# A change to a kernel

A Trainium2 kernel in raw Bass. Each change is traced through the code before it is run; then its result is given, and at the end why.

## The inputs

From the reference program:

~~~python
D_MODEL = 1024
BATCH = 1
SEQ = 256
DEPTH = 1
HEAD_DIM = 128
N_HEADS_MOBA = 8
N_HEADS_GDN = 8
MOBA_WIDTH = N_HEADS_MOBA * HEAD_DIM
GDN_WIDTH = N_HEADS_GDN * HEAD_DIM
MOBA_BLOCK = 256
MOBA_TOPK = 3
MOBA_Q_CHUNK = 32
GDN_CHUNK = 64
CONV_WIDTH = 4
ROPE_THETA = 10000.0
D_FF = -(-8 * D_MODEL // (3 * 256)) * 256
PLE_DIM = 256
EPS = 1e-6
IN_SIZES = (MOBA_WIDTH, MOBA_WIDTH, MOBA_WIDTH, 3 * GDN_WIDTH, GDN_WIDTH,
            N_HEADS_GDN, N_HEADS_GDN, D_MODEL, D_MODEL)
IN_SPLITS = tuple(int(s) for s in np.cumsum(IN_SIZES)[:-1])
IN_WIDTH = int(sum(IN_SIZES))
DEPTH_2 = 2
GRID_W = 64
CTX_LEN = 256
N_MOD = 6
SSD_HEADS = 16
SSD_HEAD_DIM = 64
SSD_INNER = SSD_HEADS * SSD_HEAD_DIM
SSD_GROUPS = 4
SSD_STATE = 128
SSD_CONV = 5
SSD_CHUNK = 128
SSD_BC = SSD_GROUPS * SSD_STATE
SSD_CONV_DIM = SSD_INNER + 2 * SSD_BC
SSD_STATE_COLS = SSD_CONV_DIM + 2 * SSD_HEADS
CF_CH = 1024
CF_KERNEL = 31
AB_IN = SSD_INNER + SSD_STATE_COLS + 2 * CF_CH
HG_HEADS = 8
def setup_inputs(seed=0):
    out = dict(first_inputs(seed))
    for name, value in second_inputs(seed + 1).items():
        if name != "x":
            out[name + "_2"] = value
    return out
def setup_inputs(seed=0):
    import zlib
    import numpy as np
    out = dict(_drawn_inputs(seed))
    spreads = {}
    factors = {'ctx_2': 4.794,
     'c_ctx_2': 3.672,
     'ssd_conv_b_2': 8.0,
     'ssd_d_2': 7.697,
     'ssd_norm_g_2': 3.192,
     'cf_dw_b_2': 8.0,
     'cf_ln_g_2': 4.587,
     'cf_ln_b_2': 27.106,
     'hg_lb_2': 21.544,
     'hg_norm_g_2': 3.378}
    for name, (base, spread) in spreads.items():
        noise = np.random.default_rng([zlib.crc32(name.encode()), seed]).standard_normal(out[name].shape)
        drawn = base * np.exp(spread * noise) if base else spread * noise
        out[name] = jnp.asarray(drawn.astype(out[name].dtype))
    for name, factor in factors.items():
        out[name] = (out[name] * factor).astype(out[name].dtype)
    return out
~~~

## The kernel

This version passes the check below. Parts that the changes do not touch are left out, as marked.

~~~python
from contextlib import ExitStack, contextmanager
import numpy as np
import concourse.bass as bass
from concourse import mybir
F32 = mybir.dt.float32
I32 = mybir.dt.int32
ALU = mybir.AluOpType
ACT = mybir.ActivationFunctionType
AX = mybir.AxisListType
P = 128
D = 1024
DC = D // P
# ... lines 13 to 18 left out
SLOTS = 6
WIDE = 256
SLOT = 2048
S_HEADS, S_HD, S_GROUPS = 16, 64, 4
EXPERTS = 16
CHOICES = 2
CAP = 64
# ... lines 26 to 32 left out
def constant_table():
# ... lines 34 to 71 left out
    c["before"] = np.tile((k[None, :] < k[:, None]).astype(f).reshape(1, 16), (P, 1))
# ... lines 73 to 93 left out
def vector_plan():
    pieces, cols, tile, row = [], {}, 0, 0
    for name, n in VECTORS:
        cols[name] = []
        done = 0
# ... lines 99 to 132 left out
            def _(pool):
                self.clear(pool)
# ... lines 135 to 137 left out
def stage(nc, *names):
    held = ExitStack()
    sems = [held.enter_context(nc.semaphore(f"{n}_{PAST.stages % 2}")) for n in names]
    with nc.Block() as block:
        @block.gpsimd
        def _(pool):
            PAST.clear(pool)
        yield (block, *sems)
    PAST.replace(held, sems)
class Feed:
    def __init__(self, nc, hold):
        self.buf = hold(nc.sbuf_tensor("weights", [P, SLOTS, SLOT], F32))
        self.loaded = [hold(nc.semaphore(f"weights_loaded{s}")) for s in range(SLOTS)]
        self.plans = []
# ... lines 152 to 157 stand in the diff
    def load(self, sp, src, shift=0):
        slot = self.issued % SLOTS
        k, n = src.shape[1], src.shape[2]
        dst = self.buf[:, slot, 0:k * n].rearrange("p (k n) -> p k n", k=k)
        sp.dma_start(dst, src).then_inc(self.loaded[slot], 16)
        self.issued += 1
# ... lines 164 to 167 left out
        k, n = shape
        return self.buf[:, slot, 0:k * n].rearrange("p (k n) -> p k n", k=k)
    def first(self, sp, units):
# ... lines 171 to 178 stand in the diff
                if before:
                    before(sp, 0, j)
                sp.wait_ge(matmuls_done, done[j - SLOTS])
                self.load(sp, source(0, j))
        else:
            with sp.Fori(0, iterations - 1) as i:
                for j in range(per):
                    if before:
                        before(sp, i + 1, j)
                    back = j + per - SLOTS
                    if back < per:
                        sp.wait_ge(matmuls_done, i * per_iteration + done[back])
                    else:
                        sp.wait_ge(matmuls_done, (i + 1) * per_iteration + done[back - per])
                    self.load(sp, source(i + 1, j))
# ... lines 194 to 205 stand in the diff
                self.load(sp, source(0, j))
class Kit:
    def __init__(self, nc, hold):
# ... lines 209 to 212 left out
        self.bank = [hold(nc.psum_tensor(f"bank{b}", [P, 512], F32)) for b in range(8)]
        self.feed = Feed(nc, hold)
# ... lines 215 to 229 left out
    def c(self, name, rows=P):
        at, n = CONST_AT[name]
        if name in FIRST_BLOCK_ONLY:
            return self.const_first[0:rows, at - KEPT_WORDS:at - KEPT_WORDS + n]
        return self.const[0:rows, at:at + n]
    def col(self, name, k=0):
        at = COLS[name][k]
        return self.vec[:, at:at + 1]
    def cols(self, name, k, n):
        at = COLS[name][k]
        assert COLS[name][k + n - 1] == at + n - 1
        return self.vec[:, at:at + n]
def turn(kit, groups):
    nc = kit.nc
    with stage(nc, "turned", "copied_v", "copied_a") as (block, turned, copied_v, copied_a):
# ... lines 245 to 256 left out
        def _(dve):
            for n, (sources, dst) in list(enumerate(groups))[0::2]:
                dve.wait_ge(turned, n + 1)
                total = sum(s.shape[0] for s in sources)
                src = kit.bank[n % 4][0:dst.shape[0], 0:total]
                if len(dst.shape) == 3:
                    src = src.rearrange("p (a b) -> p a b", a=dst.shape[1])
                dve.tensor_copy(dst, src).then_inc(copied_v, 1)
        @block.scalar
        def _(act):
            for n, (sources, dst) in list(enumerate(groups))[1::2]:
                act.wait_ge(turned, n + 1)
                total = sum(s.shape[0] for s in sources)
                src = kit.bank[n % 4][0:dst.shape[0], 0:total]
                if len(dst.shape) == 3:
                    src = src.rearrange("p (a b) -> p a b", a=dst.shape[1])
                act.copy(dst, src).then_inc(copied_a, 1)
# ... lines 274 to 312 left out
def rmsnorm(kit, x, parts, tiles=DC, width=D, loads=None, prepare=None, root_bank=1, tail=False, whole=None, by_vector_last=(3, 7)):
    nc = kit.nc
    T = x.shape[2]
# ... lines 316 to 329 left out
                def _(sp):
                    loads(sp)
# ... lines 332 to 399 left out
def project_programs(kit, x, ktiles, T, widths, evacuate):
    feed = kit.feed
    done, n = [], 0
# ... lines 403 to 427 left out
def project_steps(kit, x, ktiles, T, widths, banks):
    feed = kit.feed
    done, n = [], 0
# ... lines 431 to 433 left out
    bank = lambda n: kit.bank[banks[n % len(banks)]][:, 0:T]
# ... lines 435 to 449 left out
def project(kit, x, ktiles, T, widths, evacuate, engine="vector", before=None):
# ... lines 451 to 453 left out
        def _(sp):
            if before:
                before(sp)
            sync(sp, ready)
        @block.tensor
        def _(pe):
            tensor(pe, ready, evacuated)
        if engine == "vector":
            @block.vector
            def _(dve):
                drain(dve, ready, evacuated, step)
        else:
            @block.scalar
            def _(act):
                drain(act, ready, evacuated, step)
def project_loop(kit, x, T, iterations, evacuate, beside, norm):
    nc = kit.nc
    feed = kit.feed
    per = 2 * SLOTS
    with stage(nc, "tiles_ready", "evacuated", *norm.SIGNALS) as (block, ready, evacuated, *norm_signals):
        norm.bind(*norm_signals)
        @block.sync
        def _(sp):
            feed.run(sp, ready, [2 * (j + 1) for j in range(SLOTS)], per)
        @block.tensor
        def _(pe):
            with pe.Fori(0, iterations) as i:
                n = 0
                for j in range(SLOTS):
                    unit = feed.arrive(pe, (DC, WIDE), rounds=i)
                    for m in range(2):
                        pe.wait_ge(evacuated, i * per + n + 1)
# ... lines 486 to 494 left out
        def _(dve):
            dve.sem_inc(evacuated, 4)
            norm.vector(dve)
            with dve.Fori(0, iterations) as i:
                for n in range(per):
                    dve.wait_ge(ready, i * per + n + 1)
                    evacuate(dve, i, n, kit.bank[n % 4][:, 0:T]).then_inc(evacuated, 1)
        @block.scalar
        def _(act):
            beside(act)
def project_down(kit, x, T, unit_ktiles, evacuate, engine="vector", before=None):
    nc = kit.nc
    feed = kit.feed
    units = len(unit_ktiles)
    with stage(nc, "units_used", "evacuated", "step") as (block, used, evacuated, step):
        @block.sync
        def _(sp):
            if before:
                before(sp)
            feed.run(sp, used, [u + 1 for u in range(units - 1)] + [units - 1 + DC])
        @block.tensor
        def _(pe):
            at, total = 0, sum(unit_ktiles)
            for u, kt in enumerate(unit_ktiles):
                unit = feed.arrive(pe, (kt, D))
                for m in range(DC):
# ... lines 521 to 523 left out
                    if u == units - 1:
                        last.then_inc(used, 1)
                if u < units - 1:
                    last.then_inc(used, 1)
                at += kt
        def drain(eng):
            s = Signal(step)
            for m in range(DC):
                eng.wait_ge(used, units + m)
# ... lines 533 to 535 left out
            def _(dve):
                drain(dve)
        else:
            @block.scalar
            def _(act):
                drain(act)
# ... lines 542 to 549 left out
            def _(act):
                act.activation(r[:, 0, 0:1], kit.c("ones")[:, 0:1], ACT.Sqrt)
                for n in range(pairs):
                    act.activation(sq[:, n, :], x(n), ACT.Square).then_inc(squared, 1)
                for n in range(pairs):
                    act.wait_ge(mean_ready, n + 1)
                    act.activation(r[:, n, :], r[:, n, :], ACT.Sqrt).then_inc(root_ready, 1)
# ... lines 557 to 591 left out
def softplus(kit, x, out, n):
    nc = kit.nc
    with ExitStack() as mem:
# ... lines 595 to 597 left out
        with stage(nc, "a", "exp_ready", "one_plus", "log_ready", "v") as (block, a, exp_ready, one_plus, log_ready, vsem):
            @block.scalar
            def _(act):
                act.activation(e[:, :], x, ACT.Abs).then_inc(a, 1)
                act.wait_ge(a, 1)
                act.activation(e[:, :], e[:, :], ACT.Exp, scale=-1.0).then_inc(exp_ready, 1)
                act.wait_ge(one_plus, 1)
                act.activation(w[:, :], u[:, :], ACT.Ln).then_inc(log_ready, 1)
            @block.vector
            def _(dve):
                v = Signal(vsem)
                dve.wait_ge(exp_ready, 1)
# ... lines 610 to 616 left out
def rope(kit, qk):
    nc = kit.nc
    with ExitStack() as mem:
# ... lines 620 to 623 left out
        with stage(nc, "swapped", "bank_read", "v") as (block, swapped, bank_read, vsem):
            @block.tensor
            def _(pe):
                for n in range(8):
                    if n >= 2:
                        pe.wait_ge(bank_read, n - 1)
                    pe.matmul(kit.bank[n % 2][:, :], kit.c("rot"), qk[:, 2 * n:2 * n + 2, :].rearrange("p a b -> p (a b)"),
                              start=True, stop=True).then_inc(swapped, 1)
# ... lines 632 to 645 left out
def moba(kit, qkv, v_tok, y):
    nc = kit.nc
    scale = HD ** -0.5
    with ExitStack() as mem:
# ... lines 650 to 652 left out
        with stage(nc, "scored", "maxed", "exped", "normed", "pt_ready", "pt_copied", "y_ready", "y_copied", "v") as (
# ... lines 654 to 723 left out
            def _(act):
# ... lines 725 to 731 left out
                def copy_output(h):
                    act.wait_ge(y_ready, h + 1)
                    act.copy(y[:, h, :], kit.bank[4 + h % 2][:, 0:SEQ]).then_inc(y_copied, 1)
# ... lines 735 to 741 left out
def conv_and_norm_beside_project(kit, x, weight, heads, pre, projection, keep):
    nc = kit.nc
    sync, tensor, bank, tiles = projection
# ... lines 745 to 747 left out
    with ExitStack() as mem:
# ... lines 749 to 751 left out
        with stage(nc, "tiles_ready", "evacuated", "conv_ready", "finished", "squared", "summed", "mean_ready", "root_ready",
# ... lines 753 to 755 left out
            def _(sp):
                sync(sp, ready)
            @block.tensor
            def _(pe):
                def total(p):
# ... lines 761 to 763 left out
                    pe.matmul(kit.bank[4 + p % 2][:, :], kit.c("ones"), sq[:, p % 2, :], start=True, stop=True).then_inc(summed, 1)
# ... lines 765 to 822 left out
def attention_beside_project(kit, qkv, vt, y, projection, finish):
    nc = kit.nc
    scale = HD ** -0.5
    sync, tensor, bank, tiles = projection
    SWAPS, GROUPS = 8, 4
    swap_of = lambda n: (n % 2) * 4 + n // 2
    with ExitStack() as mem:
# ... lines 830 to 836 left out
        with stage(nc, "tiles_ready", "evacuated", "swapped", "swap_read", "rotated", "v_turned", "v_copied", "scored", "maxed", "exped",
# ... lines 838 to 844 left out
            def _(sp):
                sync(sp, ready)
# ... lines 847 to 950 left out
            def _(act):
# ... lines 952 to 956 left out
                def copy_output(h):
                    act.wait_ge(y_ready, h + 1)
                    act.copy(y[:, h, :], kit.bank[4 + h % 2][:, 0:SEQ]).then_inc(y_copied, 1)
                for n in range(tiles):
                    act.wait_ge(ready, n + 1)
                    finish(act, n, bank(n)).then_inc(evacuated, 1)
                    if n >= 4 and n % 2 == 0 and n // 2 - 2 < HEADS:
# ... lines 964 to 970 stand in the diff
    for k in range(DC):
        for g in range(4):
            last = pe.matmul(bank[32 * g:32 * g + 32, at:at + P], kit.cond[:, k, :],
                             units[g // 2][:, k, (g % 2) * P:(g % 2 + 1) * P], start=k == 0, stop=k == DC - 1)
            if k == DC - 1 and g in (1, 3):
                last.then_inc(used, 1)
def gdn_scalars(kit, u, w_ba, bias, alog, mem):
# ... lines 978 to 981 left out
    sums = kit.bank[1][:, 0:16].rearrange("p (t n) -> p t n", t=2)
    totals = kit.bank[1][:, 16:24]
    cond, staged, chunks = kit.cond, kit.staged, MOD_CHUNKS[0]
    e, one, ln = [mem.enter_context(kit.sb(n, [P, 2, HEADS])) for n in ("sp_e", "sp_u", "sp_w")]
    with stage(nc, "cond_zeroed", "cond_ready", "used", "drained", "ba_ready", "beta_ready", "raw_ready", "abs_ready", "e_ready", "one_plus", "log_ready",
               "g_ready", "sums_ready", "copied", "exp_ready", "v") as (
            block, cond_zeroed, cond_ready, used, drained, ba_ready, beta_ready, raw_ready, abs_ready, e_ready, one_plus, log_ready, g_ready, sums_ready,
            copied, exp_ready, vsem):
        @block.sync
        def _(sp):
            kit.feed.run(sp, used, [j + 1 for j in range(2 * len(chunks))])
        @block.tensor
        def _(pe):
            kit.wait_small(pe)
            for t in range(2):
                for k in range(DC):
                    last = pe.matmul(b0[:, t, :], u[:, k, t * P:(t + 1) * P], w_ba[:, k, :], start=k == 0, stop=k == DC - 1)
# ... lines 999 to 1010 stand in the diff
            act.activation(cond[:, :, 0], kit.cols("c_ctx_2", 0, 8), ACT.Silu).then_inc(cond_ready, 1)
            act.activation(cond[:, :, 1], kit.cols("c_2", 0, 8), ACT.Silu).then_inc(cond_ready, 1)
            act.wait_ge(ba_ready, 1)
# ... lines 1014 to 1016 left out
            act.wait_ge(abs_ready, 1)
            act.activation(e[:, :, :], e[:, :, :], ACT.Exp, scale=-1.0).then_inc(e_ready, 1)
# ... lines 1019 to 1031 stand in the diff
            dve.memset(cond[:, :, :], 0.0).then_inc(cond_zeroed, 1)
            kit.wait_small(dve)
            dve.wait_ge(beta_ready, 1)
# ... lines 1035 to 1043 left out
            dve.scalar_tensor_tensor(g[:, :, :], raw[:, :, :], -1.0, alog[:, :].unsqueeze(1).broadcast_to([P, 2, 8]),
                                     ALU.mult, ALU.mult).then_inc(g_ready, 1)
            dve.wait_ge(sums_ready, 1)
            v.link(dve, dve.tensor_copy(gc[:, :, :], sums))
            dve.tensor_tensor(kdec[:, 0, :], totals, gc[:, 0, :], ALU.subtract).then_inc(copied, 1)
# ... lines 1049 to 1055 stand in the diff
    kT = lambda h, t: qkv[:, 8 + h0 + h, t * P:(t + 1) * P]
    q4 = lambda t: qkv[:, h0:h0 + 4, t * P:(t + 1) * P]
    k4 = lambda t: qkv[:, 8 + h0:12 + h0, t * P:(t + 1) * P]
    v1 = lambda h, t: qkv[:, 16 + h0 + h, t * P:(t + 1) * P]
    four = lambda ap: ap.rearrange("p (h n) -> p h n", h=4)
    with ExitStack() as mem:
        new = lambda name, n: mem.enter_context(kit.sb(name, [P, n, 4, P]))
        ktok, vtok = new("k_tok", 2), new("v_tok4", 2)
        at, attn = new("a_t", 2), new("attn_t", 2)
        flat = lambda ap: ap.rearrange("p h n -> p (h n)")
        turn(kit, [([kT(h, t) for h in range(4)], flat(ktok[:, t])) for t in range(2)]
             + [([v1(h, t) for h in range(4)], flat(vtok[:, t])) for t in range(2)])
        with ExitStack() as mem2:
# ... lines 1069 to 1076 stand in the diff
                        for h in range(4):
                            pe.matmul(kit.bank[t][:, h * P:(h + 1) * P], g[:, t, h0 + h:h0 + h + 1].broadcast_to([P, P]),
                                      kit.c("tri_f"), start=True, stop=True)
                        for h in range(4):
                            last = pe.matmul(kit.bank[2 + t][:, h * P:(h + 1) * P],
                                             beta[:, t, h0 + h:h0 + h + 1].broadcast_to([P, P]), kit.c("ident"),
                                             start=True, stop=True)
                        last.then_inc(rows_ready, 1)
# ... lines 1085 to 1087 left out
                    for t in range(2):
                        pe.wait_ge(kb_ready, t + 1)
                        for h in range(4):
# ... lines 1091 to 1096 stand in the diff
                    for t in range(2):
                        dve.wait_ge(rows_ready, t + 1)
                        for h in range(4):
                            ins = dve.scalar_tensor_tensor(dec[:, t, h, :], kit.bank[t][:, h * P:(h + 1) * P],
                                                           gc[:, t, h0 + h:h0 + h + 1], kit.c("neg_f"), ALU.subtract, ALU.add)
                            ins.then_inc(args_ready, 1)
                        dve.tensor_tensor(kb[:, t], k4(t), four(kit.bank[2 + t][:, :]), ALU.mult).then_inc(kb_ready, 1)
                        col = (lambda s: s[:, t, h0:h0 + 4].unsqueeze(2).broadcast_to([P, 4, P]))
                        v.by(dve.tensor_tensor(vtok[:, t], vtok[:, t], col(beta), ALU.mult))
                        v.by(dve.tensor_tensor(ktok[:, t], ktok[:, t], col(kdec if t == 0 else kbe), ALU.mult))
                    dve.wait_ge(exp_ready, 2)
                    v.by(dve.tensor_tensor(qe[:, 0], q4(1), eg[:, 0], ALU.mult))
                    dve.wait_ge(exp_ready, 3)
                    for t in range(2):
                        dve.wait_ge(products_ready, t + 1)
# ... lines 1112 to 1114 left out
                def _(act):
                    act.wait_ge(args_ready, 4)
                    act.activation(dec[:, 0], dec[:, 0], ACT.Exp).then_inc(exp_ready, 1)
# ... lines 1118 to 1123 stand in the diff
                block, masked, p_ready, p_copied, ed_ready, e_done, d_done, mod_used, mod_drained):
            bank_of = lambda b: kit.bank[6 + (b // 4 - chunks[0] // 4)]
            @block.sync
            def _(sp):
                kit.feed.run(sp, mod_used, [j + 1 for j in range(2 * len(chunks))])
            @block.tensor
            def _(pe):
                def below(level, t):
# ... lines 1132 to 1134 left out
                        pe.wait_ge(p_copied, n - 1)
                        pe.wait_ge(d_done, n - 1)
                    for h in range(4):
# ... lines 1138 to 1148 stand in the diff
                    if level in (3, 5) and later:
                        b = later.pop(0)
                        modulation_chunk(kit, pe, mod_used, b, bank_of(b))
# ... lines 1152 to 1174 left out
            def _(act):
                for level in range(7):
                    for t in range(2):
# ... lines 1178 to 1181 left out
                        act.copy(pm[:, t], four(kit.bank[t][:, :])).then_inc(p_copied, 1)
                act.wait_ge(mod_used, 2 * len(chunks))
                for q in sorted({b // 4 for b in chunks}):
                    at = [(b % 4) * P for b in chunks if b // 4 == q]
                    act.copy(kit.staged[:, q, at[0]:at[-1] + P], bank_of(4 * q)[:, at[0]:at[-1] + P]).then_inc(mod_drained, 1)
# ... lines 1187 to 1203 left out
        with stage(nc, "u_ready", "w_ready", "s_ready", "n_ready", "o_ready", "a_copied", "v_copied") as (
# ... lines 1205 to 1231 left out
            def _(act):
                act.wait_ge(u_ready, 1)
                act.copy(vn0, four(kit.bank[0][:, :])).then_inc(a_copied, 1)
                act.wait_ge(n_ready, 1)
                act.copy(vn1, four(kit.bank[3][:, :])).then_inc(a_copied, 1)
                act.wait_ge(o_ready, 1)
                act.copy(out[:, h0:h0 + 2, :], kit.bank[4][:, :].rearrange("p (a b) -> p a b", a=2)).then_inc(a_copied, 1)
            @block.vector
            def _(dve):
                dve.wait_ge(w_ready, 1)
                dve.tensor_scalar(nw, four(kit.bank[1][:, :]), -1.0, None, ALU.mult).then_inc(v_copied, 1)
                dve.wait_ge(s_ready, 1)
                dve.tensor_copy(s1, four(kit.bank[2][:, :])).then_inc(v_copied, 1)
                dve.wait_ge(o_ready, 1)
                dve.tensor_copy(out[:, h0 + 2:h0 + 4, :], kit.bank[5][:, :].rearrange("p (a b) -> p a b", a=2)).then_inc(v_copied, 1)
def gated_hidden(kit, x, T, widths, hidden, zero, norm):
    nc = kit.nc
    feed = kit.feed
    done, m = [], 0
# ... lines 1251 to 1259 left out
            def _(pool):
                pool.memset(zero, 0.0).then_inc(zeroed, 1)
                pool.wait_ge(zeroed, 1)
                for r in range(MOST_ROWS // P):
                    pool.dma_start(kit.token_rows[r * P:(r + 1) * P, :], zero).then_inc(kit.rows_zeroed, 16)
                pool.wait_ge(kit.rows_zeroed, 16 * (MOST_ROWS // P))
            @block.sync
            def _(sp):
                feed.run(sp, pair_ready, done)
# ... lines 1269 to 1286 left out
            def _(act):
                for n in range(done[-1]):
                    act.wait_ge(pair_ready, n + 1)
                    if n >= 2:
                        act.wait_ge(hidden_ready, n - 1)
                    act.activation(sg[:, n % 2, :], kit.bank[n % 2][:, 0:T], ACT.Silu).then_inc(silu_ready, 1)
            @block.vector
            def _(dve):
                norm.vector(dve)
                for n in range(done[-1]):
                    dve.wait_ge(silu_ready, n + 1)
                    dve.tensor_tensor(hidden[:, n, :], sg[:, n % 2, :], kit.bank[2 + n % 2][:, 0:T], ALU.mult).then_inc(hidden_ready, 1)
# ... lines 1299 to 1311 left out
        def _(sp):
            sp.dma_start(kit.const[:, 0:FIRST_CONST], const[:, 0:FIRST_CONST]).then_inc(const_loaded, 16)
            sp.dma_start(x[:, :, :], inp["x"][0].rearrange("(t p) d -> p t d", p=P)).then_inc(x_loaded, 16)
            kit.feed.first(sp, range(2))
            sp.wait_ge(const_loaded, 16)
            sp.wait_ge(x_loaded, 16)
        @block.vector
        def _(dve):
            dve.memset(rows[:, :, :], 0.0).then_inc(rows_zeroed, 1)
        @block.scalar
        def _(act):
            act.wait_ge(rows_zeroed, 1)
            act.dma_start(rows[row:row + count, tile, :], rows_of(name, inp[name])[first:first + count]).then_inc(gain_loaded, 16)
            act.wait_ge(gain_loaded, 16)
# ... lines 1326 to 1353 left out
            def _(act):
                act.dma_start(raw[:, :, :], src.rearrange("(t p) d -> p t d", p=P)).then_inc(loaded, 16)
                act.wait_ge(loaded, 16)
        turn(kit, [([raw[:, t, (c + j) * P:(c + j + 1) * P] for j in range(2) for t in range(2)], out(c))
                   for c in range(0, tiles, 2)])
def vector_only(kit, program):
    with stage(kit.nc, "v") as (block, vsem):
        @block.vector
        def _(dve):
            program(dve, Signal(vsem))
def first_block(kit, inp, h, mem0, zg, rest, rest_turned):
    nc = kit.nc
    pair = lambda ap: ap.rearrange("p a b -> p (a b)")
    with ExitStack() as mem:
# ... lines 1368 to 1372 left out
        ob = new("o_b", DC)
        with ExitStack() as m2:
            qkv = m2.enter_context(kit.sb("qkv_b", [P, 24, SEQ]))
            project_loop(kit, ux, SEQ, 2, lambda e, i, n, ps: e.tensor_scalar(
                qkv[:, bass.ds(i * 12 + n, 1), :].rearrange("p a b -> p (a b)"), ps, 1.0, None, ALU.mult), rest[1], norm)
            rest_turned()
            with ExitStack() as m3:
                qkv_a = m3.enter_context(kit.sb("qkv_a", [P, 24, SEQ]))
                conv_and_norm_beside_project(kit, qkv, lambda tap, c: kit.col("conv_w", tap * 24 + c),
                                             lambda p: pair(qkv[:, 2 * p:2 * p + 2, :]), [HD ** -0.5] * 4 + [1.0] * 4,
                                             project_steps(kit, ux, DC, SEQ, [WIDE] * 13, (0, 1, 2, 3)),
                                             lambda act, n, ps: act.copy(qkv_a[:, n, :], ps) if n < 24 else act.activation(zg[:, n - 24, :], ps, ACT.Silu))
                vt = m3.enter_context(kit.sb("v_tokens", [P, 2, D]))
                attention_beside_project(kit, qkv_a, vt, ya, project_steps(kit, ux, DC, SEQ, [WIDE] * 11, (6, 7)),
                                         lambda act, n, ps: act.activation(zg[:, n + 2, :], ps, ACT.Silu if n < 6 else ACT.Sigmoid))
# ... lines 1388 to 1394 stand in the diff
            merged = m2.enter_context(kit.sb("merged", [P, DC, SEQ]))
            tmp = m2.enter_context(kit.sb("gated_b", [P, 2, SEQ]))
            project(kit, lambda k: ya[:, k, :], DC, SEQ, [WIDE] * 4,
# ... lines 1398 to 1401 left out
            project(kit, lambda k: ob[:, k, :], DC, SEQ, [WIDE] * 4, add_b)
# ... lines 1403 to 1405 left out
        with ExitStack() as m2:
            hidden = m2.enter_context(kit.sb("ffn_hidden", [P, FF_TILES, SEQ]))
            gated_hidden(kit, ux, SEQ, [WIDE] * 11, hidden, ob[:, 0:4, :].rearrange("p c t -> p (c t)"), norm)
            project_down(kit, lambda k: hidden[:, k, :], SEQ, [2] * 11, lambda e, s, m, ps: e.tensor_copy(ya[:, m, :], ps))
        rmsnorm(kit, ya, [(slice(0, SEQ), lambda c: h[:, c, :], lambda c: kit.col("ln_post_ffn", c), None, lambda c: h[:, c, :])])
        with ExitStack() as m2:
            pt = m2.enter_context(kit.sb("p_turned", [P, 2, SEQ]))
            load_turned(kit, inp["p"][0, 0], lambda c: pair(pt[:, c:c + 2, :]), 2, "p")
            project(kit, lambda k: pt[:, k, :], 2, SEQ, [1024], lambda e, s, n, ps: e.tensor_copy(ob[:, n, :], ps))
            rmsnorm(kit, ob, [(slice(0, SEQ), lambda c: ya[:, c, :], lambda c: kit.col("ln_ple", c), None, None)])
# ... lines 1416 to 1431 left out
    for chunks in MOD_CHUNKS:
# ... lines 1433 to 1442 left out
AB_Z, AB_XBC, AB_DT, AB_V, AB_G, AB_END = 0, 1024, 3072, 3104, 4128, 5152
# ... lines 1444 to 1452 left out
    rows, at = (4 * P, 4 * P * (j // 2)) if j < 4 else (2 * P, 2 * P * (j - 4))
# ... lines 1454 to 1456 left out
def plan_second(feed, inp):
# ... lines 1458 to 1460 left out
    units = even_units(ab, kpn(inp["mod_w_2"][1]))
# ... lines 1462 to 1471 left out
def modulation_columns(kit, staged, mod, layer):
    base = kit.cols("mod_b_2", layer * 48, 48).rearrange("p (q b g) -> p q b g", q=3, g=4)
    with stage(kit.nc, "turned", "v") as (block, turned, vsem):
        @block.tensor
        def _(pe):
            for q in range(3):
                for b in range(4):
                    last = pe.transpose(kit.bank[q][:, b * P:(b + 1) * P], staged[:, q, b * P:(b + 1) * P], kit.c("ident"))
                last.then_inc(turned, 1)
        @block.vector
        def _(dve):
            for q in range(3):
                dve.wait_ge(turned, q + 1)
                for who in range(2):
                    dve.tensor_tensor(mod[:, 16 * q:16 * q + 16, who].rearrange("p (b g) -> p b g", g=4),
                                      kit.bank[q][:, :].rearrange("p (b g n) -> p b g n", b=4, g=4)[:, :, :, who], base[:, q], ALU.add).then_inc(vsem, 1)
# ... lines 1488 to 1502 left out
def even_units(ab, mod_w):
    units = [ab[:, :, base + WIDE * j:base + WIDE * (j + 1)] for j in range(4) for base in (AB_G, AB_V)]
    for i in range(EVEN_PAIRS):
        at = AB_XBC + WIDE * i if i < 8 else AB_Z + WIDE * (i - 8)
        units += [ab[:, :, at:at + WIDE]] + [mod_w[:, :, WIDE * j:WIDE * (j + 1)] for j in (2 * i, 2 * i + 1)]
    return units
def even_projections(kit, hn, line, xbc, z, acc, cond, mod, norm):
    nc = kit.nc
    feed = kit.feed
# ... lines 1512 to 1529 left out
    with ExitStack() as mem:
        sg = mem.enter_context(kit.sb("gate_sigmoid", [P, 3, T2]))
        conv31 = mem.enter_context(kit.sb("conv31_sum", [P, DC, (GRID_W + PAD) * ROWS + LAT_AT]))
        staged = mem.enter_context(kit.sb("mod_staged", [P, 512]))
# ... lines 1534 to 1537 left out
        with stage(nc, "made", "freed_a", "freed_v", "conv31_ready", "conv_ready", "finished", "staged_copied", "turned", "summed", "mean_ready",
# ... lines 1539 to 1544 left out
            def _(pool):
                pool.memset(line[:, :, :], 0.0).then_inc(line_zeroed, 1)
            @block.sync
            def _(sp):
                feed.run(sp, made_sem, released)
            @block.tensor
            def _(pe):
# ... lines 1552 to 1568 left out
                def modulate(b):
                    units = [feed.arrive(pe, (DC, WIDE)) for _ in range(2)]
# ... lines 1571 to 1609 left out
            def _(dve):
# ... lines 1611 to 1642 left out
                base = kit.cols("mod_b_2", 48, 48).rearrange("p (q b g) -> p q b g", q=3, g=4)
# ... lines 1644 to 1689 left out
            def _(act):
# ... lines 1691 to 1700 left out
                for i in range(EVEN_PAIRS):
                    for m in (2 * i, 2 * i + 1):
                        act.wait_ge(made_sem, made.after(("side", m)))
                        if m < 16:
                            act.copy(xbc[:, m, :], side_tile(m)[:, :]).then_inc(freed_a, 1)
                        else:
                            act.activation(z[:, m - 16, :], side_tile(m)[:, :], ACT.Silu).then_inc(freed_a, 1)
                    if i % 4 == 3:
# ... lines 1709 to 1711 left out
                        act.copy(staged[:, :], kit.bank[4 + i // 4][:, :]).then_inc(staged_copied, 1)
# ... lines 1713 to 1728 left out
def ssd(kit, inp, hn, xbc, z, out, spare):
    nc = kit.nc
    NT = T2 // P
    with ExitStack() as mem:
        y = hn.rearrange("p c t -> p (c t)").rearrange("p (t d) -> p t d", t=NT)
        with ExitStack() as m2:
# ... lines 1735 to 1741 left out
            with ExitStack() as m3:
# ... lines 1743 to 1759 left out
                    def _(act):
                        kit.wait_small(act)
                        act.activation(alog[:, :], alog[:, :], ACT.Exp).then_inc(a_ready, 1)
                    @block.vector
                    def _(dve):
                        dve.wait_ge(quartered, 1)
                        dve.tensor_copy(quarters[:, :], kit.bank[1][:, :]).then_inc(quarters_copied, 1)
                        dve.wait_ge(dt_ready, 1)
                        dve.tensor_tensor(dt[:, :, :], pdt, bias[:, :].unsqueeze(1).broadcast_to([P, NT, 32]), ALU.add).then_inc(vsem, 1)
                softplus(kit, flat(dt[:, :, :]), flat(dt[:, :, :]), NT * 32)
                with stage(nc, "la_ready", "sums_ready", "copied", "finished", "v") as (block, la_ready, sums_ready, copied, finished, vsem):
# ... lines 1771 to 1773 left out
                    def _(dve):
# ... lines 1775 to 1777 left out
                        dve.wait_ge(sums_ready, 1)
# ... lines 1779 to 1784 left out
                    def _(pe):
                        pe.wait_ge(la_ready, 1)
                        pe.matmul(flat(pt), kit.c("ones"), flat(la[:, :, :]), start=True, stop=True)
                        for t in range(NT):
                            pe.matmul(ps[:, t, 0:16], kit.c("tri_f"), la[:, t, 0:16], start=True, stop=True)
                            last = pe.matmul(ps[:, t, 16:32], kit.c("tri_r"), la[:, t, 16:32], start=True, stop=True)
                        last.then_inc(sums_ready, 1)
                    @block.scalar
                    def _(act):
                        act.wait_ge(copied, 1)
                        act.activation(eac[:, :, :], acum[:, :, :], ACT.Exp).then_inc(finished, 1)
                        act.activation(toend[:, :, :], toend[:, :, :], ACT.Exp).then_inc(finished, 1)
                        act.activation(etot[:, :, :], etot[:, :, :], ACT.Exp).then_inc(finished, 1)
            by_head = lambda ap: ap.rearrange("p (h q) -> p h q", q=S_HD)
            spread = lambda ap, n: ap.unsqueeze(2).broadcast_to([P, n, S_HD])
            with ExitStack() as m3:
# ... lines 1801 to 1803 left out
                with stage(nc, "cb_ready", "cb_copied", "rows_ready", "args_ready", "exp_ready", "m_ready", "xdt_ready",
# ... lines 1805 to 1808 left out
                    def _(pe):
                        def prepare(q):
# ... lines 1811 to 1815 left out
                            for d in range(2):
                                if q >= 2:
                                    pe.wait_ge(args_ready, 2 * (q - 2) + d + 1)
# ... lines 1819 to 1823 left out
                                last.then_inc(rows_ready, 1)
# ... lines 1825 to 1840 left out
                    def _(dve):
                        def args(q):
                            t, g = steps[q]
                            for d in range(2):
                                dve.wait_ge(rows_ready, 2 * q + d + 1)
# ... lines 1846 to 1851 left out
                                ins.then_inc(args_ready, 1)
                        args(0)
                        for q, (t, g) in enumerate(steps):
# ... lines 1855 to 1861 left out
                            for d in range(2):
                                dve.wait_ge(exp_ready, 2 * q + d + 1)
# ... lines 1864 to 1868 left out
                    def _(act):
                        def exps(q):
# ... lines 1871 to 1873 left out
                            act.copy(cb[:, q % 2, :], kit.bank[q % 2][:, 0:P]).then_inc(cb_copied, 1)
# ... lines 1875 to 1952 left out
def even_output(kit, y, xbc, z, so, cf, residual, loads):
    nc = kit.nc
    feed = kit.feed
    FOURTH = T2 // 4
    tiles, HALF = 2 * DC, DC // 2
    with ExitStack() as mem:
        sq = mem.enter_context(kit.sb("squares", [P, DC, T2]))
        rstd = mem.enter_context(kit.sb("rstd", [P, FOURTH]))
        with stage(nc, "turned", "skipped", "gated", "squared", "summed", "mean_ready", "root_ready", "inverted", "spread", "scaled", "ready", "evacuated", "v") as (
# ... lines 1962 to 1965 left out
            def _(sp):
                sp.wait_ge(gated, DC)
                loads(sp)
                feed.run(sp, ready, [2 * j + 2 for j in range(tiles // 2)])
            @block.tensor
            def _(pe):
# ... lines 1972 to 1986 left out
                def sums():
# ... lines 1988 to 2012 left out
            def _(act):
                act.activation(rstd[:, 0:1], kit.c("ones")[:, 0:1], ACT.Sqrt)
                for c in range(DC):
                    act.wait_ge(gated, c + 1)
                    act.activation(sq[:, c, :], so[:, c, :], ACT.Square).then_inc(squared, 1)
                act.wait_ge(mean_ready, 1)
                act.activation(rstd[:, :], rstd[:, :], ACT.Sqrt).then_inc(root_ready, 1)
# ... lines 2020 to 2050 left out
def route(kit, inp, hn, T, share, tokens, places_of, over_rows, norm):
    nc = kit.nc
    NT = T // P
    with ExitStack() as mem:
# ... lines 2055 to 2073 left out
            v.by(dve.tensor_tensor(ge[:, 0:G], ge[:, 0:G], table("before"), ALU.mult))
# ... lines 2075 to 2103 left out
            def _(act):
                norm.scalar(act)
                act.wait_ge(scored, 1)
                act.activation(score[:, :, :], ps, ACT.Sigmoid).then_inc(sigmoid_ready, 1)
                for n, (t, c) in enumerate(groups):
                    act.wait_ge(turned, n + 1)
                    act.copy(tokens[:, t, c * P:(c + 4) * P], kit.bank[2 + n % 4][:, :]).then_inc(copied, 1)
# ... lines 2111 to 2132 left out
        with stage(nc, "counted", "v") as (block, counted, vsem):
            before = kit.bank[0][:, 0:NT * 16].rearrange("p (t n) -> p t n", t=NT)
# ... lines 2135 to 2137 left out
            def _(pe):
                for t in range(NT):
                    last = pe.matmul(total, kit.c("ones"), chosen[:, t, :], start=t == 0, stop=t == NT - 1)
                for t in range(NT):
                    for s in range(t + 1):
                        last = pe.matmul(before[:, t, :], kit.c("ones") if s < t else kit.c("tri_f"), chosen[:, s, :], start=s == 0, stop=s == t)
                last.then_inc(counted, 1)
# ... lines 2145 to 2158 left out
                v.by(dve.tensor_tensor_scan(upto[:, :], kit.c("ones")[:, 0:16], start[:, :], 0.0, ALU.mult, ALU.add))
# ... lines 2160 to 2181 left out
def experts(kit, T, table, share, tokens, add, inp, layer, places_of, ahead, spare):
    nc = kit.nc
    feed = kit.feed
# ... lines 2185 to 2188 left out
    weights, places, start, upto, _, _, _ = share
    most = EXPERTS + max(1, (CHOICES * T - 1) // CAP)
# ... lines 2191 to 2236 left out
            def _(pool):
                pool.wait_ge(kit.rows_zeroed, 16 * (MOST_ROWS // P))
                for which_row in range(2):
                    for t in range(NT):
                        pool.indirect_dma_start(rows[:, :], bass.IndirectOffsetOnAxis(ap=places_of[:, which_row, t:t + 1], axis=0),
                                                tokens[:, t, :], None).then_inc(rows_written, 16)
# ... lines 2243 to 2439 left out
    feed = kit.feed
# ... lines 2441 to 2746 left out
def hgrn2(kit, x2, hn, out, norm):
    nc = kit.nc
    feed = kit.feed
    C = 64
    NCH = SEQ // C
# ... lines 2752 to 2754 left out
    with ExitStack() as mem:
# ... lines 2756 to 2772 left out
        chunks = lambda ap: ap.rearrange("p (c t) -> p c t", c=NCH)
        with stage(nc, "tile_ready", "evacuated", "shifted", "lower_exp", "f_ready", "log_ready", "rel_ready", "exp_ready",
# ... lines 2775 to 2788 left out
            def _(sp):
                feed.run(sp, tile_ready, [4, 8, 12, 16])
                feed.run(sp, tile_ready, [VBLOCKS + 6 * j + n for j in range(4) for n in (4, 5, 6)]
                         + [VBLOCKS + 24 + 2 * j for j in range(1, 5)])
            @block.vector
            def _(dve):
# ... lines 2795 to 2815 left out
                def sums(n):
# ... lines 2817 to 2963 left out
            def _(pe):
# ... lines 2965 to 2977 left out
                units = {}
# ... lines 2979 to 3130 left out
            def _(sp):
                sp.dma_start(out_dram[0].rearrange("(t p) d -> p t d", p=P), rows[:, :, :]).then_inc(stored, 16)
                sp.wait_ge(stored, 16)
def build(nc, inp, const, out):
    with ExitStack() as mem:
        kit = Kit(nc, mem.enter_context)
# ... lines 3137 to 3149 left out
        kit.small = {name: tensor for name, (tensor, _) in small.items()}
        x2 = mem.enter_context(kit.sb("x_both", [P, DC, 2 * SEQ]))
        h = x2[:, :, SEQ:2 * SEQ]
        kit.cond = mem.enter_context(kit.sb("cond", [P, DC, 32]))
        kit.mod = mem.enter_context(kit.sb("mod", [P, 48, 2]))
# ... lines 3155 to 3188 left out
~~~

## The check

Each version is built for the chip and then run in the instruction-level simulator with its race detector on. The run must end, and the outputs must be finite and agree with the reference within bounds. A version can fail by a data race, a semaphore race, a deadlock, NaN or inf, wrong values, a read of memory that it has not written, or a refusal by the build. The simulator fills memory that was never written with NaN and refuses most reads of bytes that still belong to an earlier tile.

## Change 1, to the kernel above

~~~diff
--- before.py
+++ after.py
@@ -152,6 +152,7 @@
         self.at = 0
         self.issued = 0
         self.taken = 0
+        self.left = SLOTS
     def plan(self, iterations, per, source):
         assert iterations == 1 or per % SLOTS == 0
         self.plans.append((iterations, per, source))
@@ -171,8 +172,10 @@
         _, per, source = self.plans[0]
         for j in units:
             self.load(sp, source(0, j))
-    def run(self, sp, matmuls_done, done, per_iteration=0, before=None):
+    def run(self, sp, matmuls_done, done, per_iteration=0, before=None, most_ahead=SLOTS):
         iterations, per, source = self.plans[self.at]
+        for j in range(self.left, min(SLOTS, per)):
+            self.load(sp, source(0, j))
         base = self.issued - min(SLOTS, per)
         if iterations == 1:
             for j in range(SLOTS, per):
@@ -194,12 +197,14 @@
             self.issued += per * (iterations - 2)
         def used_up(back):
             sp.wait_ge(matmuls_done, (back // per) * per_iteration + done[back % per])
-        self.run_ahead(sp, self.issued - base, used_up)
-    def run_ahead(self, sp, units, used_up):
+        self.run_ahead(sp, self.issued - base, used_up, most_ahead)
+    def run_ahead(self, sp, units, used_up, most=SLOTS):
         self.at += 1
+        self.left = SLOTS
         if self.at < len(self.plans):
             _, per, source = self.plans[self.at]
-            for j in range(min(SLOTS, per)):
+            self.left = min(SLOTS, per, most)
+            for j in range(self.left):
                 if units + j >= SLOTS:
                     assert units + j - SLOTS < units
                     used_up(units + j - SLOTS)
@@ -964,7 +969,7 @@
                         exps(n // 2 - 2)
                     if n >= 7 and n % 2 == 1 and (n - 7) // 2 < HEADS:
                         copy_output((n - 7) // 2)
-MOD_CHUNKS = ((0, 1, 2, 3, 4), (5, 6, 7, 8), (9, 10, 11))
+MOD_CHUNKS = ((0, 1), (2, 3), (4, 5, 6), (7, 8), (9, 10, 11))
 def modulation_chunk(kit, pe, used, b, bank):
     units = [kit.feed.arrive(pe, (DC, WIDE)) for _ in range(2)]
     at = (b % 4) * P
@@ -999,12 +1004,11 @@
             last.then_inc(ba_ready, 1)
             pe.wait_ge(cond_ready, 2)
             for b in chunks:
-                if b == chunks[-1]:
-                    pe.wait_ge(g_ready, 1)
-                    pe.matmul(totals, kit.c("ones"), g[:, 0, :], start=True, stop=True)
-                    pe.matmul(sums[:, 0, :], kit.c("tri_f"), g[:, 0, :], start=True, stop=True)
-                    pe.matmul(sums[:, 1, :], kit.c("tri_f"), g[:, 1, :], start=True, stop=True).then_inc(sums_ready, 1)
-                modulation_chunk(kit, pe, used, b, kit.bank[4 + b // 4])
+                modulation_chunk(kit, pe, used, b, kit.bank[4])
+            pe.wait_ge(g_ready, 1)
+            pe.matmul(totals, kit.c("ones"), g[:, 0, :], start=True, stop=True)
+            pe.matmul(sums[:, 0, :], kit.c("tri_f"), g[:, 0, :], start=True, stop=True)
+            pe.matmul(sums[:, 1, :], kit.c("tri_f"), g[:, 1, :], start=True, stop=True).then_inc(sums_ready, 1)
         @block.scalar
         def _(act):
             act.wait_ge(cond_zeroed, 1)
@@ -1019,13 +1023,11 @@
             act.activation(alog[:, :], alog[:, :], ACT.Exp).then_inc(e_ready, 1)
             act.wait_ge(one_plus, 1)
             act.activation(ln[:, :, :], one[:, :, :], ACT.Ln).then_inc(log_ready, 1)
+            act.wait_ge(used, 2 * len(chunks))
+            act.copy(staged[:, 0, 0:2 * P], kit.bank[4][:, 0:2 * P]).then_inc(drained, 1)
             act.wait_ge(copied, 1)
             act.activation(egc[:, :, :], gc[:, :, :], ACT.Exp).then_inc(exp_ready, 1)
             act.activation(kdec[:, 0, :], kdec[:, 0, :], ACT.Exp).then_inc(exp_ready, 1)
-            act.wait_ge(used, 8)
-            act.copy(staged[:, 0, :], kit.bank[4][:, :]).then_inc(drained, 1)
-            act.wait_ge(used, 10)
-            act.copy(staged[:, 1, 0:P], kit.bank[5][:, 0:P]).then_inc(drained, 1)
         @block.vector
         def _(dve):
             v = Signal(vsem)
@@ -1049,7 +1051,7 @@
             dve.wait_ge(exp_ready, 1)
             v.by(dve.tensor_tensor(kbe[:, :, :], beta[:, :, :], egc[:, :, :], ALU.mult))
     return beta, g, gc, kbe, kdec
-def gdn_group(kit, h0, qkv, scal, out, chunks):
+def gdn_group(kit, h0, qkv, scal, out, first_chunks, chunks):
     nc = kit.nc
     beta, g, gc, kbe, kdec = scal
     qT = lambda h, t: qkv[:, h0 + h, t * P:(t + 1) * P]
@@ -1069,8 +1071,12 @@
             new2 = lambda name, n: mem2.enter_context(kit.sb(name, [P, n, 4, P]))
             qe = new("q_decayed", 1)
             dec, kb, eg = new2("decay_t", 2), new2("k_beta_t", 2), new2("exp_rows", 1)
-            with stage(nc, "rows_ready", "args_ready", "exp_ready", "kb_ready", "products_ready", "v", "qe_sem") as (
-                    block, rows_ready, args_ready, exp_ready, kb_ready, products_ready, vsem, qe_sem):
+            with stage(nc, "rows_ready", "args_ready", "exp_ready", "kb_ready", "products_ready", "v", "mod_used", "mod_drained") as (
+                    block, rows_ready, args_ready, exp_ready, kb_ready, products_ready, vsem, mod_used, mod_drained):
+                first_bank_of = lambda b: kit.bank[2 + (b // 4 - first_chunks[0] // 4)]
+                @block.sync
+                def _(sp):
+                    kit.feed.run(sp, mod_used, [j + 1 for j in range(2 * len(first_chunks))], most_ahead=SLOTS - 2 * len(first_chunks))
                 @block.tensor
                 def _(pe):
                     for t in range(2):
@@ -1091,6 +1097,8 @@
                             last = pe.matmul(kit.bank[6 + t][:, h * P:(h + 1) * P], kT(h, t), kb[:, t, h, :],
                                              start=True, stop=True)
                         last.then_inc(products_ready, 1)
+                    for b in first_chunks:
+                        modulation_chunk(kit, pe, mod_used, b, first_bank_of(b))
                 @block.vector
                 def _(dve):
                     v = Signal(vsem)
@@ -1118,6 +1126,10 @@
                     act.wait_ge(args_ready, 8)
                     act.activation(eg[:, 0], four(kit.bank[1][:, :]), ACT.Exp).then_inc(exp_ready, 1)
                     act.activation(dec[:, 1], dec[:, 1], ACT.Exp).then_inc(exp_ready, 1)
+                    for b in first_chunks:
+                        act.wait_ge(mod_used, 2 * (b - first_chunks[0]) + 2)
+                        at = b % 4 * P
+                        act.copy(kit.staged[:, b // 4, at:at + P], first_bank_of(b)[:, at:at + P]).then_inc(mod_drained, 1)
         e, d, pm, am = new("inverse_t", 2), new("inverse", 2), new("below", 2), new("a_joined", 2)
         bcast = lambda name: kit.c(name).unsqueeze(1).broadcast_to([P, 4, P])
         with stage(nc, "masked", "p_ready", "p_copied", "ed_ready", "e_done", "d_done", "mod_used", "mod_drained") as (
@@ -1138,11 +1150,10 @@
                         rhs = d[:, t, h, :] if level else kit.c("ident")
                         last = pe.matmul(kit.bank[t][:, h * P:(h + 1) * P], am[:, t, h, :], rhs, start=True, stop=True)
                     last.then_inc(p_ready, 1)
-                for b in chunks[0:2]:
-                    modulation_chunk(kit, pe, mod_used, b, bank_of(b))
+                modulation_chunk(kit, pe, mod_used, chunks[0], bank_of(chunks[0]))
                 below(0, 0)
                 below(0, 1)
-                later = list(chunks[2:])
+                later = list(chunks[1:])
                 for level in range(1, 7):
                     for t in range(2):
                         below(level, t)
@@ -1388,7 +1399,7 @@
             kit.staged = m2.enter_context(kit.sb("mod_staged", [P, 3, 512]))
             scal = gdn_scalars(kit, u, kit.small["w_ba"], kit.small["dt_bias"], kit.small["a_log"], m2)
             for h0 in (0, 4):
-                gdn_group(kit, h0, qkv, scal, ob, MOD_CHUNKS[1 + h0 // 4])
+                gdn_group(kit, h0, qkv, scal, ob, *MOD_CHUNKS[1 + h0 // 2:3 + h0 // 2])
             modulation_columns(kit, kit.staged, kit.mod, 0)
         gated_head_norm(kit, lambda n: pair(ob[:, 2 * n:2 * n + 2, :]), lambda n: pair(zg[:, 2 * n:2 * n + 2, :]), 4, kit.col("gdn_norm"))
         with ExitStack() as m2:
~~~

### Trace

1. The hunks in order.
- Feed gains `self.left`, the number of units of the coming plan already loaded.
- `run` tops up `range(self.left, min(SLOTS, per))` and takes `most_ahead`.
- `run_ahead` caps its prefetch by `most` and sets `left`.
- `MOD_CHUNKS` becomes five tuples: (0,1), (2,3), (4,5,6), (7,8), (9,10,11).
- `gdn_scalars`, tensor: both chunks go to `kit.bank[4]`, and the bank 1 sums move after them.
- `gdn_scalars`, scalar: one copy of bank 4 columns 0:256 into `staged[:, 0, 0:256]`, placed before `copied`.
- `gdn_group` takes `first_chunks`. Its decay stage swaps `qe_sem` for `mod_used` and `mod_drained`, and gains a sync program, PE chunks in bank 2 or 3, and ACT copies to `kit.staged`.
- The inverse stage issues `chunks[0]` first and the rest at levels 3 and 5.
- The call passes `*MOD_CHUNKS[1 + h0 // 2:3 + h0 // 2]`.

2. Does the feed stay consistent when `left` is below SLOTS? Let s be the first unit of the scalars plan, per 4. It enters with `left` = 4, so `range(4, 4)` is empty and `base` = issued - 4 = s. `run_ahead` sees units = 4 and next per = 4, so it loads s+4..s+7. For j = 2 and 3 it calls `used_up(0)` and `used_up(1)`, which wait for 1 and 2 on `used`. Those are the slots of s and s+1, so the reuse is ordered.

3. Decay stage, h0 = 0: `most_ahead` = 6 - 4 = 2. The next plan has per 6, so `left` = 2. Units s+8 and s+9 are loaded with no wait, since 4+0 and 4+1 are below 6. They land in the slots of s+2 and s+3, which were consumed in the scalars stage, whose block has ended. The inverse stage then tops up j = 2..5, units s+10..s+13, into the slots of s+4..s+7, consumed in the decay stage before its block ended. `base` = issued - 6 = s+8, which is right. Next, units = 6 with per 4 gives waits on `used_up(0..3)`. The h0 = 4 pair repeats the same pattern. The arithmetic closes. The initial `left` = SLOTS gives an empty top-up for the first plan.

4. Do the indices cover all chunks? h0 = 0 slices [1:3], giving (2,3) and (4,5,6). h0 = 4 slices [3:5], giving (7,8) and (9,10,11). In the inverse stage `later` has two entries, popped at levels 3 and 5. Both tuples have `b // 4 - chunks[0] // 4` = 0, so bank 6 takes all three, and ACT copies only after `act.wait_ge(mod_used, 2 * len(chunks))` = 6. The plans come from `for chunks in MOD_CHUNKS:`, whose body is left out.

5. `gdn_scalars`: is there a cycle or an early read? PE finishes both chunks (`used` = 4) and then waits for `g_ready`. ACT increments `log_ready` before it waits for `used` 4, so DVE can reach `g_ready`. The ACT copy of bank 4 waits for `used` >= 4, after which PE writes only bank 1. No wait is circular and bank 4 is quiet during the copy. Chunk 0 writes columns 0:128 and chunk 1 writes 128:256, so every byte copied was written.

6. Decay stage, are banks 2 and 3 free for PE? The beta rows there are read by DVE in `four(kit.bank[2 + t][:, :])`, which increments `kb_ready`. PE passes `pe.wait_ge(kb_ready, t + 1)` for t = 1, hence 2, before the chunks. Both reads are finished, so this reuse is ordered.

7. Decay stage, can ACT's copies meet PE's writes? For h0 = 0, `first_chunks` = (2, 3). `first_bank_of(2)` = bank[2 + (0 - 0)] = bank 2, and `first_bank_of(3)` is also bank 2. Chunk 2 writes columns 256:384 over four 32-partition groups. Chunk 3 writes columns 384:512 over the same four groups.
`modulation_chunk` increments `used` at k = DC-1 for g = 1 and g = 3, so `mod_used` is 2 after chunk 2 and 4 after chunk 3. ACT's first trip is `act.wait_ge(mod_used, 2 * (2 - 2) + 2)`, that is 2, then `act.copy(..., first_bank_of(b)[:, at:at + P])` reading bank 2, columns 256:384.
At the same moment PE goes from chunk 2 to chunk 3 and starts 32 matmuls into bank 2.

8. Does anything make PE wait for the copy? `mod_drained` is incremented by the copy, but the PE loop is only `for b in first_chunks:` with `modulation_chunk`. That function waits only in `kit.feed.arrive`, for weights. Units s+6 and s+7 of chunk 3 are loaded by the scalars stage's prefetch, independently of this ACT copy. Nothing orders PE's chunk 3 behind the copy, or the copy behind chunk 3. The columns differ, but the Trainium skill's PSUM page states that a TensorE write and a ScalarE read in the same bank and 32-partition quadrant at once raise a collision even at disjoint columns, and that ordering must go by bank and quadrant. All four quadrants are shared here.

9. Could earlier ACT work delay the copy past chunk 3? ACT first does `dec` and `eg`, waiting for `args_ready` 8. Those are DVE increments that precede `kb_ready` 2 in the printed loop, so ACT may be a little behind, but it then needs only `mod_used` 2. Any delay would be timing, not an order. The old code avoided this shape: it copied bank 4 at `used` 8 while the last chunk went to bank 5.

10. The h0 = 4 pair: b = 7 gives bank 2 and b = 8 gives 2 + (2 - 1) = bank 3. ACT reads bank 2 while PE writes bank 3, so that pair is clean. `staged` gets [1, 384:512] and [2, 0:128], the places `modulation_columns` expects. All twelve column blocks are filled once.

11. Removed `qe_sem`: lines near its former scope are left out, but the printed uses go through `v` and the named semaphores. No operand in the new copies is illegal: ScalarE reads fp32 PSUM and writes SBUF.

12. Weighing: the feed, chunk indices, waits and staging close. The h0 = 0 decay stage does not: ACT's read of bank 2 after `mod_used` 2 is unordered with PE's chunk 3 writes to the same bank and quadrants, and with prefetched weights the two run together. The forecast is a PSUM bank conflict reported as a data race.

Verdict before the run: it fails with a data race (chance of passing: 8 in 100).

### Result

The version failed with a data race.

~~~text
PsumBankConflict: PSUM bank conflict (core 0): Activation READ(bank2) and the earlier PE WRITE(bank2) both use PSUM bank 2, partitions 0-31, and nothing orders them: the earlier instruction is PE instruction #923 and engine Activation is only synchronized with PE instructions through #910.
Prior Instruction I-2351 :  PE Matmult out=[dt.float32@bank2_set+384:[[512, 32], [1, 128]]] in=[dt.float32@weights_set+768:[[12288, 128], [1, 128]], dt.float32@cond_10_set+96:[[256, 128], [1, 32]]] start_tensor_calc=False stop_tensor_calc=False tile_size=(128, 32) tile_position=(0, 0) 
Current Instruction I-2406 : ACT TensorCopy wait:S[mod_used_1]>=2 out=[dt.float32@mod_staged_30_set+256:[[1536, 128], [1, 128]]] in=[dt.float32@bank2_set+256:[[512, 128], [1, 128]]]  update:S[mod_drained_1]++1
~~~

## Trying a fix

Steps 7 and 8 found this. I-2351, PE #923, is chunk 3's `k` = 3, `g` = 0 matmul at bank 2 column 384; I-2406 is ACT's copy of chunk 2 from column 256 after `mod_used` >= 2, synchronized with PE only through #910. The copy must follow every matmul of `first_chunks`.

~~~diff
--- before.py
+++ after.py
@@ -1127,6 +1127,6 @@
                     act.activation(eg[:, 0], four(kit.bank[1][:, :]), ACT.Exp).then_inc(exp_ready, 1)
                     act.activation(dec[:, 1], dec[:, 1], ACT.Exp).then_inc(exp_ready, 1)
+                    act.wait_ge(mod_used, 2 * len(first_chunks))
                     for b in first_chunks:
-                        act.wait_ge(mod_used, 2 * (b - first_chunks[0]) + 2)
                         at = b % 4 * P
                         act.copy(kit.staged[:, b // 4, at:at + P], first_bank_of(b)[:, at:at + P]).then_inc(mod_drained, 1)
~~~

ACT now waits for `mod_used` 4, the last increment of the stage's last matmul, so no PE write to bank 2 or 3 remains when it copies. PE waits for nothing that ACT does after `eg` and `dec`, so no cycle arises. Both pairs need exactly four increments. The remaining risk is a later fault hidden by this one, likely in the left-out plan loop or the topped-up feed slots. Chance of passing: 87 in 100.

The patched version passed the check.

The run confirms that with the wait for `mod_used` 4 the check passes, though not on a chip. The patch cures the fault but over-orders `h0` = 4: chunk 7's copy now waits for chunk 8 in another bank. So "The copy must follow every matmul of `first_chunks`" is too strong: separate banks would also do. That PE waits on no later ACT work rests partly on left-out lines.

## Why change 1 failed

The deciding rule is in the message and on the Trainium skill's PSUM page: order goes by bank and 32-partition quadrant, and disjoint columns do not help. Before the change, the scalars stage moved its last chunk to bank 5 while bank 4 was copied, and the inverse stage copied after all its chunks. By the skill page, if the accesses overlap on a chip, it raises `PSUM_COLLISION`, and colliding reads mostly return wrong data (not run).

The trace in hindsight. Steps 7 and 8 decided it, and they hold. Recounting agrees on units s+8 to s+13 and their slots, the five tuples, 32 matmuls per chunk, and banks 2 and 3 for chunks 7 and 8.

Step 11 on the removed `qe_sem`, and the part of step 5 that takes DVE to `g_ready`, rest partly on left-out lines. The patched version keeps both and passes, which bears them out for the simulator, along with the feed arithmetic of steps 2 and 3. The trace named no second fault, and the run showed none.

To carry over. When a change drains matmul results chunk by chunk instead of after the last one, compute the PSUM bank of each chunk for every tuple of indices, and check that the next chunk's matmuls use another bank or other quadrants of it, or wait for the copy, since separate columns of one bank and quadrant do not count as apart. Where none of these holds, the copy has to wait for the last chunk in that bank and those quadrants.
